# Start-up of the first token tile: PE-based scaling and transpose for two token blocks, an identity-matrix input, and a retimed opening load, fold and weight-split schedule

A Trainium2 kernel in Tile, reviewed for correctness before it was run.

## The reference

~~~python
import math
import jax, jax.numpy as jnp
from jax import lax
import numpy as np
D_MODEL = 1024
BATCH = 1
SEQ = 4096
DEPTH = 1
D_MIX = D_MODEL
D_ATTN = D_MIX // 2
D_POOL = D_MIX - D_ATTN
HEAD_DIM = 64
N_Q_HEADS = D_ATTN // HEAD_DIM
N_KV_HEADS = 2
Q_PER_KV = N_Q_HEADS // N_KV_HEADS
D_KV = N_KV_HEADS * HEAD_DIM
WINDOW = 128
BLOCK = 128
N_BUCKETS = 32
MAX_DISTANCE = 128
POOL_WINDOWS = (2, 4, 8, 16)
N_POOL_GROUPS = len(POOL_WINDOWS)
POOL_GROUP = D_POOL // N_POOL_GROUPS
D_IN = 2 * D_ATTN + 2 * D_KV + 2 * D_POOL
EPS = 1e-6
NEG = -1e30
kernel_name = "hymba_bidir_swa_pool_hybrid"
def rmsnorm(x, g):
    xf = x.astype(jnp.float32)
    y = xf * lax.rsqrt(jnp.mean(xf * xf, axis=-1, keepdims=True) + EPS)
    return (y * g.astype(jnp.float32)).astype(x.dtype)
def t5_bucket(rel):
    nb = N_BUCKETS // 2
    max_exact = nb // 2
    ret = jnp.where(rel > 0, nb, 0)
    n = jnp.abs(rel)
    nf = jnp.maximum(n, 1).astype(jnp.float32)
    large = max_exact + (jnp.log(nf / max_exact) / math.log(MAX_DISTANCE / max_exact)
                         * (nb - max_exact)).astype(jnp.int32)
    large = jnp.minimum(large, nb - 1)
    return ret + jnp.where(n < max_exact, n, large)
def banded_attention(q, k, v, rel_bias, sink):
    B, S = q.shape[0], q.shape[1]
    nb = S // BLOCK
    qb = q.reshape(B, nb, BLOCK, N_KV_HEADS, Q_PER_KV, HEAD_DIM)
    pad = ((0, 0), (BLOCK, BLOCK), (0, 0), (0, 0))
    kp = jnp.pad(k, pad).reshape(B, nb + 2, BLOCK, N_KV_HEADS, HEAD_DIM)
    vp = jnp.pad(v, pad).reshape(B, nb + 2, BLOCK, N_KV_HEADS, HEAD_DIM)
    kw = jnp.concatenate([kp[:, :-2], kp[:, 1:-1], kp[:, 2:]], axis=2)
    vw = jnp.concatenate([vp[:, :-2], vp[:, 1:-1], vp[:, 2:]], axis=2)
    scale = HEAD_DIM ** -0.5
    s = jnp.einsum('bnqkgd,bnskd->bnkgqs', qb, kw).astype(jnp.float32) * scale
    qi = jnp.arange(BLOCK)[:, None]
    kj = jnp.arange(3 * BLOCK)[None, :]
    rel = (kj - BLOCK) - qi
    bias = rel_bias.astype(jnp.float32)[t5_bucket(rel)]
    bias = jnp.transpose(bias, (2, 0, 1)).reshape(N_KV_HEADS, Q_PER_KV, BLOCK, 3 * BLOCK)
    key_pos = jnp.arange(nb)[:, None] * BLOCK - BLOCK + jnp.arange(3 * BLOCK)[None, :]
    valid = (jnp.abs(rel) <= WINDOW)[None] & ((key_pos >= 0) & (key_pos < S))[:, None, :]
    s = jnp.where(valid[None, :, None, None], s + bias[None, None], NEG)
    sk = sink.astype(jnp.float32).reshape(1, 1, N_KV_HEADS, Q_PER_KV, 1, 1)
    m = jnp.maximum(jnp.max(s, axis=-1, keepdims=True), sk)
    p = jnp.exp(s - m)
    p = p / (jnp.sum(p, axis=-1, keepdims=True) + jnp.exp(sk - m))
    o = jnp.einsum('bnkgqs,bnskd->bnqkgd', p.astype(v.dtype), vw)
    return o.reshape(B, S, N_Q_HEADS * HEAD_DIM)
def multiscale_pool(u, pool_w, pool_scale):
    B, S, _ = u.shape
    uf = u.astype(jnp.float32)
    c = jnp.concatenate([jnp.zeros((B, 1, D_POOL), jnp.float32), jnp.cumsum(uf, axis=1)], axis=1)
    t = jnp.arange(S)
    outs = []
    for gi, w in enumerate(POOL_WINDOWS):
        left = w // 2
        right = w - 1 - left
        lo = jnp.maximum(t - left, 0)
        hi = jnp.minimum(t + right + 1, S)
        sl = slice(gi * POOL_GROUP, (gi + 1) * POOL_GROUP)
        cg = c[..., sl]
        mean = (cg[:, hi] - cg[:, lo]) / (hi - lo).astype(jnp.float32)[None, :, None]
        outs.append(mean - uf[..., sl])
    y = jnp.stack(outs, axis=2)
    y = jnp.einsum('bsgc,gcd->bsgd', y, pool_w.astype(jnp.float32)).reshape(B, S, D_POOL)
    return (y * pool_scale.astype(jnp.float32)).astype(u.dtype)
def setup_inputs(seed: int = 0) -> dict:
    key = jax.random.key(seed)
    ks = jax.random.split(key, 10)
    f32 = jnp.float32
    x = jax.random.normal(ks[0], (BATCH, SEQ, D_MODEL), f32)
    pre_norm_g = 1.0 + 0.05 * jax.random.normal(ks[1], (DEPTH, D_MODEL), f32)
    w_in = jax.random.normal(ks[2], (DEPTH, D_MODEL, D_IN), f32) * D_MODEL ** -0.5
    rel_bias = 0.5 * jax.random.normal(ks[3], (N_BUCKETS, N_Q_HEADS), f32)
    attn_sink = 0.5 * jax.random.normal(ks[4], (DEPTH, N_Q_HEADS), f32)
    pool_w = jax.random.normal(ks[5], (DEPTH, N_POOL_GROUPS, POOL_GROUP, POOL_GROUP), f32) * POOL_GROUP ** -0.5
    pool_scale = 1.0 + 0.1 * jax.random.normal(ks[6], (DEPTH, D_POOL), f32)
    w_out = jax.random.normal(ks[7], (DEPTH, D_MIX, D_MODEL), f32) * D_MIX ** -0.5
    post_norm_g = 1.0 + 0.05 * jax.random.normal(ks[8], (DEPTH, D_MODEL), f32)
    return {"x": x, "pre_norm_g": pre_norm_g, "w_in": w_in, "rel_bias": rel_bias,
            "attn_sink": attn_sink, "pool_w": pool_w, "pool_scale": pool_scale,
            "w_out": w_out, "post_norm_g": post_norm_g}
def reference(x, pre_norm_g, w_in, rel_bias, attn_sink, pool_w, pool_scale, w_out, post_norm_g):
    B, S, _ = x.shape
    splits = [D_ATTN, D_ATTN + D_KV, D_ATTN + 2 * D_KV,
              2 * D_ATTN + 2 * D_KV, 2 * D_ATTN + 2 * D_KV + D_POOL]
    for l in range(DEPTH):
        h = rmsnorm(x, pre_norm_g[l])
        proj = jnp.einsum('bsd,de->bse', h, w_in[l])
        q, k, v, g_a, u_p, g_p = jnp.split(proj, splits, axis=-1)
        q = q.reshape(B, S, N_Q_HEADS, HEAD_DIM)
        k = k.reshape(B, S, N_KV_HEADS, HEAD_DIM)
        v = v.reshape(B, S, N_KV_HEADS, HEAD_DIM)
        a = banded_attention(q, k, v, rel_bias, attn_sink[l]) * jax.nn.silu(g_a)
        p = multiscale_pool(u_p, pool_w[l], pool_scale[l]) * jax.nn.silu(g_p)
        mixed = jnp.einsum('bse,ed->bsd', jnp.concatenate([a, p], axis=-1), w_out[l])
        x = x + rmsnorm(mixed, post_norm_g[l])
    return x
_drawn_inputs = setup_inputs
def setup_inputs(seed=0):
    import zlib
    import numpy as np
    out = dict(_drawn_inputs(seed))
    spreads = {}
    factors = {'attn_sink': 8.0}
    for name, (base, spread) in spreads.items():
        noise = np.random.default_rng([zlib.crc32(name.encode()), seed]).standard_normal(out[name].shape)
        drawn = base * np.exp(spread * noise) if base else spread * noise
        out[name] = __import__('jax').numpy.asarray(drawn.astype(out[name].dtype))
    for name, factor in factors.items():
        out[name] = (out[name] * factor).astype(out[name].dtype)
    return out
~~~

## The kernel before

This version passed the check below.

Parts that the change does not touch are left out, as marked.

~~~python
from contextlib import ExitStack
import numpy as np
import concourse.bass as bass
import concourse.tile as tile
from concourse import mybir
from concourse._compat import with_exitstack
F32 = mybir.dt.float32
F16 = mybir.dt.float16
BF16 = mybir.dt.bfloat16
I32 = mybir.dt.int32
AF = mybir.ActivationFunctionType
ALU = mybir.AluOpType
PSUM = bass.MemoryType.PSUM
DRAM = bass.MemoryType.DRAM
P = 128
S = 4096
D = 1024
KT = D // P
T = 512
NM = S // T
NB = S // P
BPM = T // P
NH = 8
PT_BUFS = 3
QH = 64
PN_BUFS = 2
QR = 32
NK = 2 * P + QR
NC = 3 * P + 1
BW = 3 * P + 2
W_BUFS = 6
EPS = 1e-6
NEG = -1e30
NF = 4 * P
FR = 32
A_GP, A_GA, A_U = 0, 4, 8
B_K, B_V, B_Q = 0, 1, 2
SB = 12
O11, O12, O21, O22, OT1, OT2, OT4, OT3 = range(8)
HK = KT // 2
UT = 2 * P
NU = S // UT
H_SCALE = 2.0**9
HALF = 2 * P
X_SQ = 1.0 / (D**0.5 * H_SCALE)
W_SCALE = 2.0**14
QKV_EVAC = 2.0**-13
UP_EVAC = 2.0**-35
GA_SCALE = 2.0**-35
P_SCALE = 2.0**14
@with_exitstack
def hybrid_layer(ctx: ExitStack, tc, io, out):
    nc = tc.nc
    ctx.enter_context(nc.allow_low_precision("float16 pairs that carry a float32"))
    const = ctx.enter_context(tc.tile_pool(name="const", bufs=1))
    comm = ctx.enter_context(tc.tile_pool(name="comm", bufs=2))
    dram = ctx.enter_context(tc.tile_pool(name="dram", bufs=1, space=DRAM))
    gemm = ctx.enter_context(tc.tile_pool(name="gemm", bufs=1, space=PSUM))
    banks = [0]
    def bank(name):
        banks[0] += 1
        return gemm.tile([P, T], F32, name=name, tag=f"acc{banks[0] % 3}")
    g_pre = const.tile([P, KT], F32, name="g_pre")
    nc.sync.dma_start(g_pre, io["g_pre"])
    mhalf = const.tile([P, 1], F32, name="mhalf")
    nc.vector.memset(mhalf, -0.5)
    raw = const.tile([P, W_BUFS, D], F32, name="raw")
    yflat = const.tile([P, NH * BW + D], F32, name="ybig")
    ybig = yflat[:, : 4 * D].rearrange("p (s d) -> p s d", s=4)
    xt = const.tile([P, 3, 2, 2, HK, HALF], F16, name="xt")
    raw16 = raw.rearrange("p s d -> p (s d)").bitcast(F16)
    wa = const.tile([P, 3, 2, 7 * HK, HALF], F16, name="wa")
    wa_rows = wa.rearrange("p q a (s k) c -> p (q a) s (k c)", s=7)
# ... lines 74 to 80 left out
    sc = const.tile([P, 18], F32, name="sc")
    isc = const.tile([P, 18], F32, name="isc")
    cg = const.tile([P, 8], F32, name="cg")
    usc = const.tile([P, 4], F32, name="usc")
    cga = const.tile([P, 2], F32, name="cga")
    invc = const.tile([P, NH], F32, name="invc")
    negc = const.tile([P, NH], F32, name="negc")
    nsink = const.tile([P, NH], F32, name="nsink")
    rowsc = const.tile([P, KT], F32, name="rowsc")
    sigma = const.tile([P, 1], F32, name="sigma")
    epss = const.tile([P, 1], F32, name="epss")
    psc = const.tile([P, 4], F32, name="psc")
# ... lines 93 to 106 left out
    FIRST = {
# ... lines 108 to 110 left out
    f_row = dram.tile([NH, 512], F32, name="f_row")
    f_scr = dram.tile([NH, FR + 1, NF], F32, name="f_scr")
    x_scr = dram.tile([NU, P, 2, 2, HK, HALF], F16, name="x_scr")
    rs_scr = dram.tile([NM, T], F32, name="rs_scr")
    yp_scr = dram.tile([NB, P, 4, P], F32, name="yp_scr")
    ga_scr = dram.tile([NB, P, 4, P], F32, name="ga_scr")
    w_scr = dram.tile([8, P, 2, HK, 512], F16, name="w_scr")
    kv_scr = dram.tile([8, P, 2, 512], F16, name="kv_scr")
    wq_scr = dram.tile([8, P, 2, 2, 512], F16, name="wq_scr")
    y_scr = dram.tile([NM, 2, P, 2, 2, HK, HALF], F16, name="y_scr")
    def load_wo(o):
        nc.sync.dma_start(wo[o], w_scr[o].rearrange("p w (h k) c -> p w h k c", h=2))
    def scale_pow(dst, n2, floor, top, op=ALU.add):
        m2 = comm.tile([P, 1], F32, name="m2", tag="m2")
        nc.vector.tensor_reduce(out=m2, in_=n2, axis=mybir.AxisListType.X, op=op)
        m3 = comm.tile([P, 1], F32, name="m3", tag="m3")
# ... lines 127 to 129 left out
        m4 = comm.tile([P, 1], F32, name="m4", tag="m4")
# ... lines 131 to 146 left out
    with ExitStack() as actx:
        pa = actx.enter_context(tc.tile_pool(name="pa", bufs=2))
        pa1 = actx.enter_context(tc.tile_pool(name="pa1", bufs=1))
        psa = actx.enter_context(tc.tile_pool(name="psa", bufs=2, space=PSUM))
        ones16 = pa1.tile([P, P], BF16, name="ones16")
        nc.vector.memset(ones16, 1.0)
        ones32 = pa1.tile([P, P], F32, name="ones32")
        nc.vector.memset(ones32, 1.0)
        cbig = pa1.tile([P, 8, T], F32, name="cbig")
        edge = pa1.tile([P, 4, 16], F32, name="edge")
        pw = pa1.tile([P, 4, P], F32, name="pw")
        wsq = pa1.tile([P, 18], F32, name="wsq")
        osq = pa1.tile([P, KT], F32, name="osq")
        raw_free, c_free = list(range(W_BUFS)), list(range(8))
        def c_get():
            return c_free.pop(0)
        E = mybir.EngineType
        now = [0.0]
        plan = []
        def due(t, fn, *args):
            plan.append((t, len(plan), fn, args))
        x_p, rs_t = {}, {}
        def first_use():
            nc.scalar.activation(pa1.tile([P, 1], F32, name="dummya"), mhalf, AF.Silu)
        def x_load(b):
            nc.sync.dma_start(ybig[:, b], io["x"][b * P : (b + 1) * P, :])
        def x_square(b, eng=None, src=None):
            junk = pa.tile([P, D], BF16, name=f"jk{b}", tag="sq")
            m, i = divmod(b, BPM)
            if i == 0:
                rs_t[m] = pa.tile([P, 2, BPM], F32, name=f"ssq{m}", tag="ssq")
            acc = rs_t[m][:, 0, i : i + 1]
            src = ybig[:, b] if src is None else src
            if eng is None:
                nc.scalar.activation(junk, src, AF.Square, scale=X_SQ, accum_out=acc)
# ... lines 182 to 184 left out
                    op0=ALU.mult, op1=ALU.add, accum_out=acc,
                )
        def x_scale(m, i, n=1):
            s, r = rs_t[m][:, 0, i : i + n], rs_t[m][:, 1, i : i + n]
            nc.gpsimd.tensor_scalar(
                out=s, in0=s, scalar1=D * EPS * X_SQ**2, scalar2=None, op0=ALU.add
            )
            nc.gpsimd.tensor_tensor(
                out=r, in0=s, in1=mhalf if n == 1 else mhalf.to_broadcast([P, n]), op=ALU.pow
            )
        def x_pair(b):
            return (
                cbig[:, 2 * b : 2 * b + 2].rearrange("p a d -> p (a d)").bitcast(F16)
                .rearrange("p (s a d) -> p s a d", s=2, a=2)
            )
        def x_high(b):
            nc.scalar.activation(
                x_pair(b)[:, :, 0], ybig[:, b].rearrange("p (s d) -> p s d", s=2), AF.Copy,
                scale=rs_t[0][:, 1, b : b + 1],
            )
        def x_low(b):
            p = x_pair(b)
            nc.vector.scalar_tensor_tensor(
                out=p[:, :, 1], in0=ybig[:, b].rearrange("p (s d) -> p s d", s=2),
                scalar=rs_t[0][:, 1, b : b + 1], in1=p[:, :, 0], op0=ALU.mult, op1=ALU.subtract,
            )
        def x_turn(b):
            h, i = divmod(b, 2)
            nc.sync.dma_start(
                xt[:, h].rearrange("p s a k t -> p (s a k) t")[:, :, i * P : (i + 1) * P],
                x_pair(b).rearrange("p s a d -> p (s a d)"), transpose=True,
            )
        XB, WB, YB = (2, 1, 0), (0, 2, 1), (1, 0, 2)
        xn_t, rb_t = {}, {}
        def couple(m, name):
            if m == 0:
                return xt[:, "XW".index(name)]
            return xt[:, {"X": XB, "Z": XB, "W": WB, "Y": YB}[name][(m - 1) % 3]]
        Y11, Y12, Y21, Y22 = range(4)
        PLACE = {
# ... lines 225 to 227 left out
        def x_nat(b):
            xn_t[b] = pa.tile([P, D], F32, name=f"xn{b}", tag="xn")
            nc.sync.dma_start(xn_t[b], io["x"][b * P : (b + 1) * P, :])
        def x_nat_square(b):
            x_square(b, None, xn_t.pop(b))
        def rs_row(m):
            nc.sync.dma_start(rs_scr[m].rearrange("(b p) -> p b", p=P), rs_t[m][:, 1])
        def rs_spread(m):
            rb_t[m] = pa1.tile([P, T], F32, name=f"rb{m}", tag="rb")
# ... lines 237 to 239 left out
        def y_view(i):
            return ybig[:, i].rearrange("p (k t) -> p k t", k=HK)
        def y_load(m, i):
            h, s = divmod(i, 2)
            t0 = m * T + h * HALF
            nc.sync.dma_start(
                y_view(i),
                io["xT"][s * 512 : s * 512 + 512, t0 : t0 + HALF].rearrange(
                    "(k p) t -> p k t", p=P
                ),
# ... lines 250 to 256 left out
        def x_hi(m, name):
            c, w, i = PLACE[name]
            nc.scalar.copy(couple(m, c)[:, w, 0], y_view(i))
        def x_lo(m, name, eng=nc.vector):
            c, w, i = PLACE[name]
            o = couple(m, c)
            eng.tensor_tensor(out=o[:, w, 1], in0=y_view(i), in1=o[:, w, 0], op=ALU.subtract)
        def x_sum(name, eng=nc.vector):
            o, a, b, op = {
                "S1": (Y22, Y21, Y22, ALU.add), "S3": (Y21, Y11, Y21, ALU.subtract),
                "S2": (Y11, Y22, Y11, ALU.subtract), "S4": (Y12, Y12, Y11, ALU.subtract),
            }[name]
            eng.tensor_tensor(out=ybig[:, o], in0=ybig[:, a], in1=ybig[:, b], op=op)
        def x_store(m, h):
            if m and h:
                nc.sync.dma_start(x_scr[2 * m + 1][:, 1], couple(m, "W")[:, 1])
            else:
# ... lines 274 to 280 left out
        gg = pa.tile([P, KT, P], BF16, name="gg", tag="yt")
        gb = g_pre.rearrange("p (k o) -> p k o", o=1).to_broadcast([P, KT, P])
        def raw_get(key):
            w_t[key] = raw_free.pop(0)
            return raw[:, w_t[key]]
        def raw_of(key):
# ... lines 287 to 293 left out
        def raw_put(key, ready=False):
            if w_t[key] >= W_BUFS:
                i = 2 * (w_t.pop(key) - W_BUFS)
                c_free.extend((i, i + 1))
                return
            raw_free.insert(0 if ready else len(raw_free), w_t.pop(key))
            if raw_wait:
                raw_load(*raw_wait.pop(0))
        def raw_load(key, src):
            if raw_free:
# ... lines 304 to 308 left out
        def w_load_c(si, i):
            w_t[si] = W_BUFS + i
            nc.sync.dma_start(raw_of(si), io["w_a"][si].rearrange("p k c -> p (k c)"))
        def gain_square():
            nc.vector.tensor_tensor(out=gg, in0=gb, in1=gb, op=ALU.mult)
        def w_fold(si, eng=nc.vector):
            eng.tensor_tensor(out=raw_k(si), in0=raw_k(si), in1=gb, op=ALU.mult)
        def w_fold_act(si, part):
            for k in range(4 * part, 4 * part + 4):
                nc.scalar.activation(
                    raw_k(si)[:, k], raw_k(si)[:, k], AF.Copy, scale=g_pre[:, k : k + 1]
                )
        def u_load(j):
            raw_load(("u", j), io["w_uT"][j])
        def u_prod(j, half, spare=0):
            wt = raw_of(("u", j))
            pp = (
                gemm.tile([P, 4, P], F32, name=f"wup{j}_{half}", tag="acc0") if spare
                else psa.tile([P, 4, P], F32, name=f"wup{j}_{half}", tag="wup", bufs=3)
# ... lines 328 to 342 left out
        def w_square_raw(si):
            t = pa.tile([P, 2, T], F32, name=f"sq{si}", tag="gp", bufs=3)
# ... lines 345 to 348 left out
        def w_norm_raw(si, of):
            first = of not in n2_t
            if first:
                n2_t[of] = psa.tile([P, 2, P], F32, name=f"n2_{of}", tag="n2")
# ... lines 353 to 358 left out
        def w_square(si):
            junk = pa.tile([P, D], BF16, name=f"wj{si}", tag="sq")
            nc.scalar.activation(junk, raw_of(si), AF.Square, accum_out=wsq[:, si : si + 1])
        def norm_prod(name, rhs):
            n2_t[name] = psa.tile([P, KT], F32, name=f"n2_{name}", tag="n2")[:, : rhs.shape[1]]
# ... lines 364 to 368 left out
        def w_scale(si):
            scale_pow(sc[:, si : si + 1], n2_t.pop(si), 1e-20, W_SCALE)
        def pair_scale(s1):
            n2 = n2_t.pop(s1)
            if len(n2.shape) == 3:
# ... lines 374 to 379 left out
        def w_scaled(si):
            nc.vector.reciprocal(isc[:, si : si + 1], sc[:, si : si + 1])
        def pair_scaled(s1):
            nc.vector.reciprocal(isc[:, s1 : s1 + 3 : 2], sc[:, s1 : s1 + 3 : 2])
        def pair_gate(s1):
            nc.vector.tensor_scalar(
                out=cg[:, s1 : s1 + 3 : 2], in0=isc[:, s1 : s1 + 3 : 2], scalar1=1.0 / H_SCALE,
# ... lines 387 to 461 left out
        KV = "kv"
# ... lines 463 to 495 left out
        def row_load():
            row_t["b"] = pa1.tile([32, NH], F32, name="rbias")
            nc.sync.dma_start(row_t["b"], io["rel_bias"])
            row_t["o"] = pa.tile([32, 512], F32, name="onehot", tag="yt")
            nc.sync.dma_start(row_t["o"], io["onehot"])
        def row_prod():
            row_t["p"] = psa.tile([NH, 512], F32, name="fp", tag="wup", bufs=3)
            nc.tensor.matmul(row_t["p"], row_t["b"], row_t["o"], start=True, stop=True)
        def row_keep():
            row_t["s"] = pa.tile([NH, 512], F32, name="fs", tag="yt")
# ... lines 506 to 513 left out
        def small_loads():
            row_t["sk"] = pa1.tile([P, NH], F32, name="sk")
# ... lines 516 to 519 left out
            row_t["m"] = pa1.tile([P, 3 * P], F32, name="mask")
# ... lines 521 to 585 left out
        def out_square(k):
            junk = pa.tile([P, D], BF16, name=f"oj{k}", tag="sq")
# ... lines 588 to 651 left out
        def u_tile(m, n):
            if (m, n) not in u_t:
                u_t[m, n] = pa.tile([P, 2, T + 16], F32, name=f"u{m}_{n}", tag="u", bufs=3)
            return u_t[m, n]
        def g_tile(m, n):
            if (m, n) not in g_t:
                g_t[m, n] = pa.tile([P, 2, T], F32, name=f"gp{m}_{n}", tag="gp", bufs=3)
            return g_t[m, n]
        def ga_tile(*key):
            if key not in s_t:
                s_t[key] = pa.tile(
# ... lines 663 to 693 left out
        def pool_tile(m, j):
# ... lines 695 to 698 left out
            for lv in range(j + 1):
                n -= 1 << lv
                nxt = pa.tile([P, T + 16], F32, name=f"ws{m}_{j}_{lv}", tag="ws")
# ... lines 702 to 716 left out
            if m == NM - 1 and j > 1:
                t = pa.tile([P, D], F32, name=f"yt{m}_{j}", tag="xn")[:, :T]
            else:
                t = pa.tile([P, T], F32, name=f"yt{m}_{j}", tag="yt")
# ... lines 721 to 790 left out
        QU, QP, QG = 2, 0, 1
        STEPS = (
# ... lines 793 to 796 left out
        def product(m, op, q):
            name, slot, what = STEPS[op]
            if what == "p1":
                acc_t[m, q, "a"] = gemm.tile([P, 2, HALF], F32, name=f"ch{m}_{q}", tag=f"acc{q}")
            elif what == "c11":
                acc_t[m, q, "b"] = psa.tile(
                    [P, 2, HALF], F32, name=f"pb{m}_{q}", tag="wup", bufs=3
                )
            elif what == "c22":
                acc_t[m, q, "a"] = gemm.tile([P, 2, HALF], F32, name=f"cl{m}_{q}", tag=f"acc{q}")
# ... lines 807 to 811 left out
            for k, wi, xi in term_order(HK):
                for c in range(2):
                    nc.tensor.matmul(
                        acc[:, c], wa[:, q, wi, slot * HK + k, c * P : (c + 1) * P], x[:, xi, k, :],
                        start=(fresh and n == 0), stop=(n > 3 * 2 * HK - 3),
                        skip_group_check=True,
                    )
                    n += 1
        def flat(acc):
            return acc.rearrange("p c t -> p (c t)")
        def keep(m, q, what):
            c_t[m, q, what] = c_get()
            nc.scalar.copy(cbig[:, c_t[m, q, what]], flat(acc_t[m, q, "a"]))
        def dest(m, q, n, h):
            hs = slice(HALF * h, HALF * h + HALF)
# ... lines 827 to 831 left out
        def join(m, q, b, part, n, h):
# ... lines 833 to 836 left out
            if q == QU:
                c_free.append(c_t.pop((m, q, part)))
        def silus(m, q, n, h, src):
            for i in range(2):
# ... lines 841 to 844 left out
        def gates(m, q, part, n, h):
            silus(m, q, n, h, cbig[:, c_t[m, q, part]].rearrange("p (c t) -> p c t", c=2))
            c_free.append(c_t.pop((m, q, part)))
        def direct_u(m):
            nc.scalar.copy(dest(m, QU, 1, 0), acc_t[m, QU, "a"])
        def direct_gates(m, q):
            silus(m, q, 1, 0, acc_t[m, q, "a"])
        ga_bank = {}
        def plain_ga(m, n, h):
            ga_bank[n, h] = acc = (
                psa.tile([P, 2, HALF], F32, name=f"pg{n}{h}", tag="wup", bufs=3) if n
                else gemm.tile([P, 2, HALF], F32, name=f"pg{n}{h}", tag=f"acc{QG}")
            )
            i = 0
            for w in range(2):
                x = couple(m, "XW"[h])[:, w]
                for k, wi, xi in term_order(HK):
                    for c in range(2):
                        nc.tensor.matmul(
                            acc[:, c],
                            wa[:, QG, wi, (2 * n + w) * HK + k, c * P : (c + 1) * P],
                            x[:, xi, k, :], start=(i == 0), stop=(i > 3 * 2 * KT - 3),
                            skip_group_check=True,
                        )
                        i += 1
        def plain_gates(m, n, h):
            silus(m, QG, n, h, ga_bank[n, h])
        def ga_store(m, n, h):
            s = s_t.pop((m, n, h))
            b0 = m * BPM + 2 * h
            for b in range(2):
# ... lines 876 to 879 left out
        def after(m, op, q, t):
# ... lines 881 to 897 left out
            if q == QU:
                if h == 0:
                    due(t + 0.8, u_edges, m, n)
                    if m == 1 and n:
                        pooling(0, 2, t + 6.0)
                        pooling(0, 3, t + 13.9)
                    elif m:
                        pooling(m - 1, 2 * n, t + (1.0 if n else 3.5))
                        pooling(m - 1, 2 * n + 1, t + (3.9 if n else 6.0))
                elif m == NM - 1:
                    pool_last(m, n, t)
        SLOT = 5.2
        PT = 2.62
        OP = 3 * PT
        MACRO = 7 * OP
        for t, b in ((0.0, 0), (0.1, 1), (0.3, 2), (0.4, 3)):
            due(t, x_load, b)
        for t, si in ((0.2, 0), (0.25, 2), (12.1, 1), (12.2, 3)):
            due(t, w_load, si, io["w_a"][si])
        due(0.5, lambda: nc.sync.dma_start(pw, io["pool_w"].rearrange("j p c -> p j c")))
        due(0.6, u_load, 0)
        due(0.7, u_load, 2)
        for b, (s, c, h, l) in enumerate(
            ((4.7, 5.95, 7.05, 8.15), (5.95, 7.1, 8.15, 9.4), (11.4, 12.5, 15.0, 16.4),
             (12.5, 13.6, 17.3, 18.0))
        ):
            due(s, x_square, b, nc.vector if b == 0 else None)
            due(c, x_scale, 0, b)
            due(h, x_high, b)
            due(l, x_low, b)
            due(l + 1.25, x_turn, b)
        due(0.5, first_use)
        due(2.0, gain_square)
        for si, s, n, f, h, l in (
            (0, 9.25, 10.4, 11.2, 13.8, 15.1), (2, 10.3, 11.5, 13.9, 16.1, 18.9),
        ):
            due(s, w_square_raw, si)
            due(n, w_norm_raw, si, 0)
            due(f, w_fold, si)
            due(h, w_high, si)
            due(l, w_low, si)
        due(12.7, pair_scale, 0)
        due(12.9, pair_scaled, 0)
        due(20.9, pair_gate, 0)
        due(20.0, row_load)
        for n, j in enumerate((0, 2)):
            for half in range(2):
                due(11.8 + 0.1 * (2 * n + half), u_prod, j, half, n and half)
                due(20.2 + 0.7 * (2 * n + half), u_fold, j, half)
        due(36.0, row_prod)
        due(37.5, row_keep)
        due(45.0, row_store)
        for t, si, i in (
            (16.3, 0, 0), (17.7, 0, 1), (19.0, 2, 0), (20.4, 2, 1), (21.7, 0, 2), (23.0, 2, 2),
            (24.4, 0, 3), (25.7, 2, 3),
        ):
            due(t, mm_block, si, i)
        after0(0, 25.7)
        after0(2, 27.0)
        c_free[:] = []
        def c_free_all():
            c_free[:] = range(4)
        due(21.5, c_free_all)
        def pair_split(s1, t):
            due(t, pair_norm, s1)
            due(t + 0.4, pair_scale, s1)
            due(t + 1.1, pair_scaled, s1)
            for i, si in enumerate((s1, s1 + 2)):
                due(t + 1.4 + 1.2 * i, w_high, si)
                due(t + 2.6 + 1.3 * i, w_low, si)
            if s1 < A_U:
                due(t + 5.3, pair_gate, s1)
        def t_first(s1, t):
            due(t, t_sums, s1)
# ... lines 972 to 978 left out
        def both(j, t, d=1.9):
            for i in range(2):
                for half in range(2):
                    due(t + d * i, u_prod, j + 2 * i, half)
                    due(t + 1.1 + 0.9 * half + d * i, u_fold, j + 2 * i, half)
        def tile0(si, t):
            due(t, mm, si)
            after0(si, t + SLOT)
            return t + SLOT
        due(17.0, w_fold, 1, nc.gpsimd)
        due(19.6, w_square, 1)
        due(19.1, w_fold, 3, nc.gpsimd)
        due(21.7, w_square, 3)
        pair_split(1, 23.0)
        due(24.5, w_square, 8)
        due(27.0, w_square, 10)
        t = tile0(1, 27.1)
        t_first(0, 29.0)
        due(31.0, u_load, 1)
        due(31.1, u_load, 3)
        t = tile0(3, t)
        t_last(0, 34.0)
        due(34.9, w_fold, 4)
        due(t + 1.3, w_square, 4)
        due(t + 4.4, w_fold, 6)
        due(t + 5.7, w_square, 6)
        pair_split(8, t)
# ... lines 1006 to 1016 left out
        t_first(8, t - 1.5)
        due(t + 2.5, w_fold, 5)
        due(t + 3.8, w_square, 5)
        due(t - 1.0, w_load, 5, io["w_a"][5])
        due(t + 3.0, w_load, 7, io["w_a"][7])
        pair_split(4, t - 0.1)
        t = tile0(11, t)
        t_last(8, t + 4.0)
        due(t + 0.5, w_fold, 7)
        due(t + 1.8, w_square, 7)
        t = tile0(4, t)
# ... lines 1028 to 1036 left out
        def x_loads(m, *ts):
            for i, (a, b) in enumerate(ts):
                due(a, x_nat, m * BPM + i)
                due(b, x_nat_square, m * BPM + i)
            due(ts[-1][1] + 1.3, x_scale, m, 0, BPM)
            due(ts[-1][1] + 3.3, rs_row, m)
        x_loads(1, (27.0, 33.0), (28.0, 35.0), (36.0, 42.0), (37.0, 44.0))
# ... lines 1044 to 1052 left out
        due(t1 + 6.0, x_store, 1, 1)
        for i, name in enumerate(("S1", "S3", "S2", "S4")):
            due(t1 + 4.0 + 1.25 * i, x_sum, name)
        cast(1, "S2", t1 + 9.0)
# ... lines 1057 to 1067 left out
        def macro_x(m, t, op, s21, s4, s3, ys):
# ... lines 1069 to 1086 left out
            due(op(6) + 6.0, x_store, m + 1, 1)
            for i, name in enumerate(("S1", "S3", "S2", "S4")):
                due(T0[m + 1] - (0.8 if m == 1 else 2.86) + 1.25 * i, x_sum, name)
        def x_ahead(m, t, spread=50.0):
# ... lines 1091 to 1096 left out
        def kv_level():
            k, v = SB + B_K, SB + B_V
            lev = n2_t["lev"] = comm.tile([P, 1], F32, name="lev", tag="lev")
# ... lines 1100 to 1102 left out
        def kv_even():
            w = raw_of(SB + B_V)
            nc.scalar.activation(w, w, AF.Copy, scale=n2_t.pop("lev"))
        def kv_pair():
            k, v = SB + B_K, SB + B_V
            at_(1, 15.0, w_load, v, io["w_b"][B_V])
            at_(1, 27.0, w_fold_act, v, 0)
            at_(1, 29.6, w_fold_act, v, 1)
            at_(5, 2.0, w_load, k, io["w_b"][B_K])
            at_(5, 29.0, w_load, v, io["w_b"][B_V])
            for t, si, part in ((9.5, k, 0), (12.1, k, 1), (35.6, v, 0), (38.2, v, 1)):
# ... lines 1114 to 1219 left out
    pb = ctx.enter_context(tc.tile_pool(name="pb", bufs=2, reuse_waits="tile"))
    pb1 = ctx.enter_context(tc.tile_pool(name="pb1", bufs=1, reuse_waits="tile"))
    ps_s = ctx.enter_context(tc.tile_pool(name="ps_s", bufs=1, space=PSUM, reuse_waits="tile"))
    ps_o = ctx.enter_context(tc.tile_pool(name="ps_o", bufs=1, space=PSUM, reuse_waits="tile"))
    RK = 3 * UT
    k_all = pb1.tile([P, 2, RK + UT], F16, name="k_all")
    wq_b.append(pb1.tile([P, 2, 2, HK, P], F16, name="wq_c"))
    p_all = pb1.tile([P, 4, BW], F32, name="p_all")
# ... lines 1228 to 1291 left out
    s_bank = [ps_s.tile([P, 2, 512], F32, name=f"s{i}") for i in range(2)]
# ... lines 1293 to 1322 left out
    def logits(b, half, i):
        nk, lo, j0 = columns(b), keys(b)[0] * P, 2 * half
        if i == 0:
            nm_t[b, half] = pb.tile([P, 4], F32, name=f"nm{b}_{half}", tag="nm")
            den_t[b, half] = pb.tile([P, 4], F32, name=f"den{b}_{half}", tag="den")
            rd_t[b, half] = pb.tile([P, 2, 4], F32, name=f"rd{b}_{half}", tag="rd")
# ... lines 1329 to 1371 left out
    def probs(b, half, i):
        nk = len(keys(b)) * P
        if i == ORDER[0]:
            pn_t[b, half] = pb.tile(
# ... lines 1376 to 1397 left out
    ORDER = (0, 2, 1, 3)
# ... lines 1399 to 1507 left out
    def proj_k(u, i):
        kv_t[u] = gemm.tile([P, 2, UT], F32, name=f"kv{u}", tag=f"acc{i}")
# ... lines 1510 to 1530 left out
    def rest_k(u):
        split_l(k_part(u, 0), k_part(u, 1), kv_t[u][:, 0])
    def again_k(u, eng=nc.gpsimd):
        if ru(u) and ru(u) * UT % RK == 0:
            eng.tensor_copy(k_all[:, :, RK:], k_all[:, :, :UT])
    def v_tile(u):
        v_t[u] = pb.tile([P, 2, 2, P], F16, name=f"vv{u}", tag="v", bufs=3)
# ... lines 1538 to 1543 left out
    KV_STEPS = {
# ... lines 1545 to 1548 left out
    def kv_product(m, what, bank, onto=None):
        name, slot = KV_STEPS[what]
        if onto is None:
            kv_t[m, "kv", what] = (
                ps_o.tile([P, UT], F32, name=f"k{what}_{m}", tag="o") if bank == "o"
                else gemm.tile([P, UT], F32, name=f"k{what}_{m}", tag=f"acc{bank}")
# ... lines 1555 to 1588 left out
    def high_v(u, m, src):
        v = vt_t[u] = pb.tile([P, 2, UT], F16, name=f"vt{u}", tag="vt", bufs=1)
# ... lines 1591 to 1602 left out
    def q_acc(key, bank):
        kv_t[key] = gemm.tile([P, 2, UT], F32, name="aq" + "_".join(map(str, key)), tag=f"acc{bank}")
# ... lines 1605 to 1620 left out
    def q_tile(u, half):
        q_t[u, half] = pb.tile([P, 2, 2, UT], F16, name=f"q{u}_{half}", tag=f"q{half}", bufs=1)
# ... lines 1623 to 1628 left out
    def keep_kq(u, half, m, i):
        nc.scalar.copy(q_tile(u, half)[:, 0], kq[m, i])
    def rest_kq(u, half, m, i, eng=nc.gpsimd):
        q = q_t[u, half]
        eng.tensor_tensor(out=q[:, 1], in0=kq.pop((m, i)), in1=q[:, 0], op=ALU.subtract)
# ... lines 1634 to 1638 left out
    def q_keep(m):
        kq[m, 1] = pb.tile([P, 2, UT], F32, name=f"kq1_{m}", tag="kq1", bufs=1)
        nc.scalar.mul(kq[m, 1], kv_t[m, "p1"], QKV_EVAC)
    def q_join(m, what, i, o):
        if o == 2 and what == "p5":
            kq[m, 2] = pb.tile([P, 2, UT], F32, name=f"kq2_{m}", tag="kq2", bufs=1)
# ... lines 1645 to 1657 left out
    def values_cut(b, bank):
        o_ps = ps_o.tile([P, 4, P], F32, name=f"o{b}", tag="o")
        p_ps = gemm.tile([P, 512], F32, name=f"ob{b}", tag=f"acc{bank}")
# ... lines 1661 to 1688 left out
    def values(b, bank=None):
# ... lines 1690 to 1693 left out
        o_ps = o_t[b] = ps_o.tile([P, 4, P], F32, name=f"o{b}", tag="o")
# ... lines 1695 to 1713 left out
    def gate_side(b, side):
        if side:
            at[b] = pb.tile([P, 4, P], F32, name=f"at{b}", tag="at")
# ... lines 1717 to 1722 left out
    def gate(b):
        if isinstance(o_t[b], tuple):
            return gate_side(b, 0)
        at[b] = pb.tile([P, 4, P], F32, name=f"at{b}", tag="at")
# ... lines 1727 to 1732 left out
    def high(u, name, f):
        if u:
            tag = {"12": "s1"}.get(name, name)
            y = pb.tile([P, 4, 2, P], F16, name=f"y{name}_{u}", tag=f"y{tag}", bufs=1)
# ... lines 1737 to 1740 left out
        nc.scalar.copy(y[:, :, 0], f(u))
    def low(u, name, f, eng=nc.gpsimd):
        y = y_t[u, name]
        eng.tensor_tensor(out=y[:, :, 1], in0=f(u), in1=y[:, :, 0], op=ALU.subtract)
# ... lines 1745 to 1757 left out
    def pool_in(u, i):
        yf[u, i] = pb.tile([P, 4, P], F32, name=f"yf{i}_{u}", tag=f"yf{i}", bufs=1)
        nc.sync.dma_start(yf[u, i], yp_scr[rb(2 * u + i)])
    def sum1(u):
        yf[u, 2] = pb.tile([P, 4, P], F32, name=f"s1_{u}", tag="s1", bufs=1)
        nc.vector.tensor_tensor(out=yf[u, 2], in0=a21(u), in1=a22(u), op=ALU.add)
    def sum3(u, eng=nc.gpsimd):
        eng.tensor_tensor(out=a21(u), in0=a11(u), in1=a22(u), op=ALU.subtract)
    def sum2(u):
# ... lines 1767 to 1778 left out
    LO, HI = slice(0, 512), slice(512, D)
    last_z = {}
    def last_product(i, name, o, c, first, part=slice(0, 512)):
        if first:
# ... lines 1783 to 1787 left out
            else:
                last_z[i, c, 0] = gemm.tile([P, part.stop], F32, name=f"z{i}{c}", tag=f"acc{n}")
# ... lines 1790 to 1799 left out
    QUARTERS = slice(0, 256), slice(256, 512)
# ... lines 1801 to 1805 left out
    def last_square(i, c, part=slice(0, 512)):
        n = part.stop - part.start
        junk = pb.tile([P, 512], BF16, name=f"jkz{i}{c}", tag="junk", bufs=1)
# ... lines 1809 to 1813 left out
    def last_mean():
        ss = ss_t[0]
        ms = rs_t["last"] = pb.tile([P, 1], F32, name="ms_last", tag="ms")
# ... lines 1817 to 1819 left out
    def last_root():
        ms = pb.tile([P, 1], F32, name="ms_root", tag="ms")
        nc.vector.tensor_tensor(out=ms, in0=ss_t[0][:, 4:5], in1=rs_t.pop("last"), op=ALU.add)
        rs_t[0, 1] = pb.tile([P, 1], F32, name="rs_last", tag="rs")
# ... lines 1824 to 1830 left out
    def product(u, name, o, tag, acc=None):
        y = y_t.pop((u, name))
        if acc is None:
            z_t[u, tag] = gemm.tile([P, 512], F32, name=f"m{name}_{u}", tag=f"acc{tag}")
# ... lines 1835 to 1842 left out
    def open_unit(u):
        if u > 1:
            mo_t[u] = [pb.tile([P, D], F32, name=f"mo{u}_0", tag="mo0", bufs=2)]
# ... lines 1846 to 1849 left out
        ss_t[u] = pb.tile([P, 5], F32, name=f"ss{u}", tag="ss")
# ... lines 1851 to 1853 left out
    def open_second(u):
        mo_t[u].append(pb.tile([P, D], F32, name=f"mo{u}_1", tag="mo1", bufs=1))
    def square(u, i, c, bank=None):
        junk = pb.tile([P, 512], BF16, name=f"jkb{u}_{i}{c}", tag="junk", bufs=1)
# ... lines 1858 to 1861 left out
    def gain11(u, bank=0):
        nc.vector.tensor_tensor(
            out=mo_t[u][0][:, LO], in0=z_t[u, bank], in1=gpost[:, LO], op=ALU.mult
        )
    def gain(u, i, cs, eng=nc.gpsimd):
        mo = mo_t[u][i][:, cs]
        eng.tensor_tensor(out=mo, in0=mo, in1=gpost[:, cs], op=ALU.mult)
# ... lines 1869 to 1876 left out
    def mean(u, i):
        ss = ss_t[u]
        ms = pb.tile([P, 1], F32, name=f"ms{u}_{i}", tag="ms")
# ... lines 1880 to 1883 left out
        rs_t[u, i] = pb.tile([P, 1], F32, name=f"rs{u}_{i}", tag="rs")
# ... lines 1885 to 1911 left out
    dummy = pb1.tile([P, 1], F32, name="dummy")
# ... lines 1913 to 1943 left out
    M, MK = 2.6, 1.3
# ... lines 1945 to 2155 left out
    V, G = nc.vector, nc.gpsimd
# ... lines 2157 to 2262 left out
    for i, c, t in ((0, 0, 48.5), (0, 1, 51.1), (1, 0, 53.7)):
        at_(t - 0.09, last_square, i, c)
        at_(t - 0.05, last_gain, i, c)
    ending(0, 0, 51.03, 53.5, True)
    for part, t in zip(QUARTERS, (55.0, 56.3)):
        at_(t - 0.09, last_square, 1, 1, part)
# ... lines 2269 to 2286 left out
    E = mybir.EngineType
    with tc.manual_schedule(engines={E.PE, E.DVE, E.Activation, E.Pool, E.SP}):
        for t, n, fn, args in sorted(plan, key=lambda s: s[:2]):
            fn(*args)
def math_sqrt(v):
    return float(v) ** 0.5
def _bucket_table():
    rel = np.arange(512) - 255
    n = np.abs(rel)
    nf = np.maximum(n, 1).astype(np.float32)
    large = 8 + (
        np.log(nf / np.float32(8)).astype(np.float32) / np.float32(np.log(16.0)) * np.float32(8)
    ).astype(np.int32)
    b = np.where(rel > 0, 16, 0) + np.where(n < 8, n, np.minimum(large, 15))
    return (np.arange(32)[:, None] == b[None, :]).astype(np.float32)
def _edge_table():
    t = np.concatenate([np.arange(8), np.arange(S - 8, S)])
    rows = []
    for w in (2, 4, 8, 16):
        left, right = w // 2, w - 1 - w // 2
        rows.append(w / (np.minimum(t + right + 1, S) - np.maximum(t - left, 0)))
    return np.asarray(rows, np.float32)
def kernel(x, pre_norm_g, w_in, rel_bias, attn_sink, pool_w, pool_scale, w_out, post_norm_g):
    import concourse.bacc as bacc
    from concourse.bass_utils import run_bass_kernel_spmd
    x2 = np.asarray(x).reshape(S, D)
    w = np.asarray(w_in).reshape(D, 2304)
    wo = np.asarray(w_out).reshape(D, D)
    def tiles(cols, n):
        return np.ascontiguousarray(cols.reshape(KT, P, n, P).transpose(2, 1, 0, 3))
    ga = w[:, 768:1280].reshape(D, 2, 4, 64).transpose(0, 2, 1, 3).reshape(D, 512)
    wq = w[:, :512].reshape(D, 2, 4, 64).transpose(0, 2, 1, 3).reshape(D, 512)
    wo_a = wo[:512].reshape(2, 4, 64, D).transpose(1, 0, 2, 3).reshape(512, D)
    key = np.arange(3 * P)[None, :] - P - np.arange(P)[:, None]
    arrays = {
        "x": np.ascontiguousarray(x2),
        "xT": np.ascontiguousarray(x2.T),
        "g_pre": np.ascontiguousarray(np.asarray(pre_norm_g).reshape(KT, P).T),
        "w_a": np.concatenate([tiles(w[:, 1792:2304], 4), tiles(ga, 4)], axis=0),
        "w_uT": np.ascontiguousarray(w[:, 1280:1792].T.reshape(4, P, D)),
        "w_b": tiles(np.concatenate([w[:, 512:640], w[:, 640:768], wq], axis=1), 6),
        "rel_bias": np.ascontiguousarray(np.asarray(rel_bias)),
        "sink": np.ascontiguousarray(np.asarray(attn_sink).reshape(NH)),
        "pool_w": np.ascontiguousarray(np.asarray(pool_w).reshape(4, P, P)),
        "pool_scale": np.ascontiguousarray(np.asarray(pool_scale).reshape(4, P).T),
        "w_out": np.concatenate([wo_a, wo[512:]], axis=0).reshape(KT, P, D),
        "g_post": np.ascontiguousarray(np.asarray(post_norm_g).reshape(D)),
        "onehot": _bucket_table(),
        "mask": np.where(np.abs(key) <= P, 0.0, NEG).astype(np.float32),
        "edge": _edge_table().reshape(64),
    }
    nc = bacc.Bacc("TRN2", target_bir_lowering=False, num_devices=1, dynamic_dma_scratch_size=1024)
    io = {
        n: nc.dram_tensor(f"in_{n}", a.shape, mybir.dt.from_np(a.dtype), kind="ExternalInput").ap()
        for n, a in arrays.items()
    }
    out = nc.dram_tensor("out_0", (S, D), F32, kind="ExternalOutput").ap()
    with tile.TileContext(nc, schedule_with_timeline_sim=True) as tc:
        hybrid_layer(tc, io, out)
    r = run_bass_kernel_spmd(nc, [{f"in_{n}": a for n, a in arrays.items()}], core_ids=[0])
    return r.results[0]["out_0"].reshape(1, S, D)
~~~

## The change

The change shortens the opening of the kernel, before the first projection matmuls. Token blocks 0 and 1 no longer go through a scaled fp16 split and a DMA transpose. A matmul against `eye` scaled by the row's inverse RMS turns and scales them into PSUM, and ScalarE and VectorE cut the result into its high and low fp16 parts in `xt`. Loads, weight folds, weight splits and the first four `mm_block` calls move earlier to use the time gained, and the `u_prod` products move later.

~~~diff
--- before.py
+++ after.py
@@ -60,9 +60,8 @@
     def bank(name):
         banks[0] += 1
         return gemm.tile([P, T], F32, name=name, tag=f"acc{banks[0] % 3}")
     g_pre = const.tile([P, KT], F32, name="g_pre")
-    nc.sync.dma_start(g_pre, io["g_pre"])
     mhalf = const.tile([P, 1], F32, name="mhalf")
     nc.vector.memset(mhalf, -0.5)
     raw = const.tile([P, W_BUFS, D], F32, name="raw")
     yflat = const.tile([P, NH * BW + D], F32, name="ybig")
@@ -190,8 +189,37 @@
                 out=s, in0=s, scalar1=D * EPS * X_SQ**2, scalar2=None, op0=ALU.add
             )
             nc.gpsimd.tensor_tensor(
                 out=r, in0=s, in1=mhalf if n == 1 else mhalf.to_broadcast([P, n]), op=ALU.pow
+            )
+        eye = pa1.tile([P, P], F32, name="eye")
+        xc_t = {}
+        def x_diagonal(b):
+            d = xc_t["d", b] = pa.tile([P, P], F32, name=f"xd{b}", tag="xd")
+            nc.gpsimd.tensor_scalar(
+                out=d, in0=eye, scalar1=rs_t[0][:, 1, b : b + 1], scalar2=None, op0=ALU.mult
+            )
+        def x_cross(b):
+            d = xc_t.pop(("d", b))
+            for half in range(2):
+                acc = xc_t[b, half] = (
+                    gemm.tile([P, 4, P], F32, name=f"xc{b}_{half}", tag="acc0") if b and half
+                    else psa.tile([P, 4, P], F32, name=f"xc{b}_{half}", tag="wup", bufs=3)
+                )
+                for k in range(HK):
+                    c0 = half * 512 + k * P
+                    nc.tensor.matmul(
+                        acc[:, k], ybig[:, b, c0 : c0 + P], d, start=True, stop=True
+                    )
+        def x_place(b, half, a):
+            h, i = divmod(b, 2)
+            return xt[:, h, half, a, :, i * P : (i + 1) * P]
+        def x_cross_high(b, half):
+            nc.scalar.copy(x_place(b, half, 0), xc_t[b, half])
+        def x_cross_low(b, half):
+            nc.vector.tensor_tensor(
+                out=x_place(b, half, 1), in0=xc_t.pop((b, half)), in1=x_place(b, half, 0),
+                op=ALU.subtract,
             )
         def x_pair(b):
             return (
                 cbig[:, 2 * b : 2 * b + 2].rearrange("p a d -> p (a d)").bitcast(F16)
@@ -909,47 +937,54 @@
         SLOT = 5.2
         PT = 2.62
         OP = 3 * PT
         MACRO = 7 * OP
-        for t, b in ((0.0, 0), (0.1, 1), (0.3, 2), (0.4, 3)):
+        for t, b in ((0.0, 0), (0.1, 1), (0.4, 2), (0.41, 3)):
             due(t, x_load, b)
-        for t, si in ((0.2, 0), (0.25, 2), (12.1, 1), (12.2, 3)):
+        due(0.15, lambda: nc.sync.dma_start(g_pre, io["g_pre"]))
+        due(0.35, lambda: nc.sync.dma_start(eye, io["eye"]))
+        for t, si in ((0.2, 0), (0.25, 2), (0.7, 1), (0.71, 3)):
             due(t, w_load, si, io["w_a"][si])
         due(0.5, lambda: nc.sync.dma_start(pw, io["pool_w"].rearrange("j p c -> p j c")))
         due(0.6, u_load, 0)
-        due(0.7, u_load, 2)
-        for b, (s, c, h, l) in enumerate(
-            ((4.7, 5.95, 7.05, 8.15), (5.95, 7.1, 8.15, 9.4), (11.4, 12.5, 15.0, 16.4),
-             (12.5, 13.6, 17.3, 18.0))
-        ):
-            due(s, x_square, b, nc.vector if b == 0 else None)
-            due(c, x_scale, 0, b)
+        due(0.65, u_load, 2)
+        due(0.5, first_use)
+        due(2.0, gain_square)
+        for b, s, t in ((0, 4.9, 7.4), (1, 6.3, 9.4)):
+            due(s, x_square, b, None if b else nc.vector)
+            due(s + 1.2, x_scale, 0, b)
+            due(s + 1.3, x_diagonal, b)
+            due(t, x_cross, b)
+            for half in range(2):
+                due(t + 2.2 + 0.6 * half, x_cross_high, b, half)
+                due(t + 2.8 + 0.7 * half, x_cross_low, b, half)
+        for b, s, h, l in ((2, 9.3, 12.9, 14.9), (3, 12.9, 15.9, 17.0)):
+            due(s, x_square, b, None if b > 2 else nc.vector)
+            due(s + 1.2, x_scale, 0, b)
             due(h, x_high, b)
             due(l, x_low, b)
             due(l + 1.25, x_turn, b)
-        due(0.5, first_use)
-        due(2.0, gain_square)
         for si, s, n, f, h, l in (
-            (0, 9.25, 10.4, 11.2, 13.8, 15.1), (2, 10.3, 11.5, 13.9, 16.1, 18.9),
+            (0, 7.4, 8.5, 7.0, 11.9, 13.1), (2, 8.5, 9.5, 8.2, 14.1, 16.0),
         ):
             due(s, w_square_raw, si)
             due(n, w_norm_raw, si, 0)
             due(f, w_fold, si)
             due(h, w_high, si)
             due(l, w_low, si)
-        due(12.7, pair_scale, 0)
-        due(12.9, pair_scaled, 0)
-        due(20.9, pair_gate, 0)
+        due(10.6, pair_scale, 0)
+        due(10.7, pair_scaled, 0)
+        due(18.9, pair_gate, 0)
         due(20.0, row_load)
         for n, j in enumerate((0, 2)):
             for half in range(2):
-                due(11.8 + 0.1 * (2 * n + half), u_prod, j, half, n and half)
+                due(17.5 + 0.1 * (2 * n + half), u_prod, j, half, n and half)
                 due(20.2 + 0.7 * (2 * n + half), u_fold, j, half)
         due(36.0, row_prod)
         due(37.5, row_keep)
         due(45.0, row_store)
         for t, si, i in (
-            (16.3, 0, 0), (17.7, 0, 1), (19.0, 2, 0), (20.4, 2, 1), (21.7, 0, 2), (23.0, 2, 2),
+            (12.5, 0, 0), (13.7, 0, 1), (15.0, 2, 0), (16.4, 2, 1), (21.7, 0, 2), (23.0, 2, 2),
             (24.4, 0, 3), (25.7, 2, 3),
         ):
             due(t, mm_block, si, i)
         after0(0, 25.7)
@@ -984,11 +1019,11 @@
         def tile0(si, t):
             due(t, mm, si)
             after0(si, t + SLOT)
             return t + SLOT
-        due(17.0, w_fold, 1, nc.gpsimd)
+        due(17.0, w_fold, 1)
         due(19.6, w_square, 1)
-        due(19.1, w_fold, 3, nc.gpsimd)
+        due(18.2, w_fold, 3)
         due(21.7, w_square, 3)
         pair_split(1, 23.0)
         due(24.5, w_square, 8)
         due(27.0, w_square, 10)
@@ -2333,8 +2368,9 @@
         "g_post": np.ascontiguousarray(np.asarray(post_norm_g).reshape(D)),
         "onehot": _bucket_table(),
         "mask": np.where(np.abs(key) <= P, 0.0, NEG).astype(np.float32),
         "edge": _edge_table().reshape(64),
+        "eye": np.eye(P, dtype=np.float32),
     }
     nc = bacc.Bacc("TRN2", target_bir_lowering=False, num_devices=1, dynamic_dma_scratch_size=1024)
     io = {
         n: nc.dram_tensor(f"in_{n}", a.shape, mybir.dt.from_np(a.dtype), kind="ExternalInput").ap()
~~~

## The check

The check is the build for the chip, then a run in the instruction-level simulator with its race detector on. The run must end, and the outputs must be finite and agree with the reference within bounds. The ways it can end:

A. it passes
B. a data race: two accesses to the same memory (SBUF, PSUM or DRAM) that nothing orders, a PSUM bank conflict among them
C. a semaphore race: a wait that different increments can meet, or an increment or clear that is not ordered with a wait and can change what the wait sees
D. deadlock or hang: instructions wait on each other for ever, whether the build finds the cycle, the simulator stops, or the run times out
E. NaN or inf turns up in an output or on the way
F. wrong values: finite, but they differ from the reference by more than the check allows
G. a read of memory that was never written or still holds another tile's data, or an access out of bounds
H. the build refuses the kernel: no space, an operand or instruction that the hardware rules do not allow, or a check of the builder such as low-precision accumulation
I. the chip stops the program with an error

## The review, before the run

The plan runs as `for t, n, fn, args in sorted(plan, ...)`. The due times are therefore the trace order, and Tile derives its dependencies from that order. A consumer traced before its producer gets no wait. It reads old bytes, and the producer is held behind it as a write-after-read.

**Least trusted place: `mm_block` against `w_low`.**
- The new tuples are `(0, 7.4, 8.5, 7.0, 11.9, 13.1)` and `(2, 8.5, 9.5, 8.2, 14.1, 16.0)`. This gives `w_high(0)` 11.9, `w_low(0)` 13.1, `w_high(2)` 14.1, `w_low(2)` 16.0.
- The products are `(12.5, 0, 0), (13.7, 0, 1), (15.0, 2, 0), (16.4, 2, 1)`.
- `mm_block(0, 0)` at 12.5 is traced before `w_low(0)` at 13.1. `mm_block(2, 0)` at 15.0 is traced before `w_low(2)` at 16.0.
- Before the change the order held: `w_low(0)` 15.1 then 16.3, and `w_low(2)` 18.9 then 19.0. `pair_split(1, 23.0)` also keeps it: its lows fall at 25.6 and 26.9, before `tile0(1, 27.1)`.
- The body of `mm_block` is not shown. Its spacing of about 1.34 µs equals 24 matmuls of 128 columns at about 56 ns, the warm gap in the Trainium skill, "TensorE: Matmul & The Clock Gate". That is eight k-tiles times three terms, so the low-weight term belongs to the block.
- `wa` is a `const` tile. Its high half is written at 11.9, so the tile already has a slot and the build has little reason to object. Its low half for slice 0 has no earlier writer visible.
- The simulator holds NaN there, and one NaN term poisons the accumulated gate columns of tokens 0–127. The same happens for slice 2.

**Weight norm.** `w_fold(0)` at 7.0 now precedes `w_square_raw(0)` at 7.4, so the squares already contain the gain before `gg` presumably weights them again. This shifts the squared norm behind `sc` by about the gain squared. `isc` is the reciprocal of the same `sc`, and the gain is near 1, so fp16 range and output should survive.

**New PE path, layout.** `acc[:, k]` is `ybig[:, b, c0:c0+P].T @ d`, giving feature rows and token columns with `c0 = half*512 + k*P`. `x_place` selects `xt[:, h, half, a, :, i*P:(i+1)*P]`, the (s a k) t order that `x_turn` wrote. Shapes agree at [P, 4, P]. Safe.

**PSUM.** Each `xc` tile is 512 fp32, one bank. Four single-shot `start=True, stop=True` matmuls use disjoint columns, so clearing flags loses nothing. The Trainium skill's "PSUM — Partial Sum Buffer" describes packed transposes the same way. `x_cross_low` has one PSUM input. Safe.

**Slots.** `wup` takes xc0_0, xc0_1 and xc1_0, with last reads at 10.2, 10.9 and 12.2. The next three users come at 17.5–17.7. `acc0` holds xc1_1 until 12.9, then wup2_1 at 17.8. No cycle.

**Order inside the new path.** For block 0: square 4.9, scale 6.1, diagonal 6.2, cross 7.4, highs 9.6 and 10.2, lows 10.2 and 10.9. For block 1 the last low is 12.9, before `mm_block(0, 1)` at 13.7. `eye` loads at 0.35. Safe.

**Blocks 2 and 3.** `x_scale` at 10.5 and 14.1 precedes `x_high` at 12.9 and 15.9. `x_turn` at 16.15 and 18.25 is earlier than before, so later reuse of `cbig` stays behind it. Safe.

**`raw` slots.** w0, w2, u0, u2, w1 and w3 fill exactly `W_BUFS = 6`, in the old order. Safe.

**`g_pre`.** It loads at 0.15. Its first visible reader is `gain_square` at 2.0, and `gb` is only a view. Safe.

**Space.** `eye` adds 512 B and `xd` 1 KiB per partition. SBUF is tight (`wa` alone is 84 KiB, and the DMA scratch is cut to 1024), so a refused build is possible.

**Races and semaphores.** All accesses go through tracked tiles, with no hand-written waits.

The low-weight order is not closed by any visible line. Whether it appears as NaN or as an uninitialised-read report depends on the simulator, and NaN fill favours the former.

A 0.15, B 0.02, C 0.01, D 0.03, E 0.51, F 0.05, G 0.16, H 0.06, I 0.01

Forecast: E

## The result

The version read memory that it had not written, or went out of bounds.

~~~text
RuntimeError: Attempt to read data for sbuf tensor wa_72 (id: 11) accessed memory that's uninitialized
~~~

## The repair

A later version passed the same check. Against the failing version:

~~~diff
--- before.py
+++ after.py
@@ -977,19 +977,19 @@
         due(20.0, row_load)
         for n, j in enumerate((0, 2)):
             for half in range(2):
                 due(17.5 + 0.1 * (2 * n + half), u_prod, j, half, n and half)
                 due(20.2 + 0.7 * (2 * n + half), u_fold, j, half)
         due(36.0, row_prod)
         due(37.5, row_keep)
         due(45.0, row_store)
         for t, si, i in (
-            (12.5, 0, 0), (13.7, 0, 1), (15.0, 2, 0), (16.4, 2, 1), (21.7, 0, 2), (23.0, 2, 2),
+            (13.2, 0, 0), (13.7, 0, 1), (16.1, 2, 0), (16.4, 2, 1), (21.7, 0, 2), (23.0, 2, 2),
             (24.4, 0, 3), (25.7, 2, 3),
         ):
             due(t, mm_block, si, i)
         after0(0, 25.7)
         after0(2, 27.0)
         c_free[:] = []
         def c_free_all():
             c_free[:] = range(4)
         due(21.5, c_free_all)
~~~

## Why

**The lines.** The splits and products at issue are queued with `due(t, fn, *args)`. The emitting loop that is printed, at the end of the kernel, is `for t, n, fn, args in sorted(plan, key=lambda s: s[:2])`; a loop of its own for this phase may lie in the lines left out. The due time thus sets the order in which these operations are traced, and Tile takes its dependencies from that order.

The change set the weight splits with `(0, 7.4, 8.5, 7.0, 11.9, 13.1), (2, 8.5, 9.5, 8.2, 14.1, 16.0)`. The last two numbers are the times of `w_high` and `w_low`. It set the first products with `(12.5, 0, 0), (13.7, 0, 1), (15.0, 2, 0), (16.4, 2, 1)`.

**Order of events.** The sorted times for the two slices are:

- slice 0: `w_high` 11.9, `mm_block(0, 0)` 12.5, `w_low` 13.1, `mm_block(0, 1)` 13.7;
- slice 2: `w_high` 14.1, `mm_block(2, 0)` 15.0, `w_low` 16.0, `mm_block(2, 1)` 16.4.

The products that run on later in the kernel read `wa[:, q, wi, ...]` with `wi` over the high and the low half. `mm_block` reads the same pair, as far as the message and the repair show. When `mm_block(0, 0)` is traced, the low half of slice 0 in `wa` has no writer, so no wait is made. `w_low(0)` is then ordered behind that read instead of ahead of it. The matmul reads never-written bytes of `wa`, and the simulator stops with "accessed memory that's uninitialized" for `wa_72`. Slice 2 repeats the mistake with 15.0 against 16.0.

The old schedule kept the order: 15.1 before 16.3, and 18.9 before 19.0.

**The repair.** It moves two numbers. `(13.2, 0, 0)` now follows `w_low(0)` at 13.1, and `(16.1, 2, 0)` follows `w_low(2)` at 16.0. Each low half is now traced as written before it is read, so Tile makes the matmul wait for it. This cures the fault and does not merely silence the check: the product uses the intended low weights, and the version passed the whole check, values included. `(13.7, 0, 1)` and `(16.4, 2, 1)` already lay behind their splits and are unchanged.

**What has nothing to do with it.** The repair leaves the rest of the change as it was: the `eye` input, `x_diagonal`, `x_cross`, the cuts into `xt`, the moved loads, and the fold placed before the squares. All of it passed with the repair. The risk of space raised in the review is thereby closed, and that of the weight norm as far as this check's inputs go.

**Not settled.** The message names the tensor, not the instruction or the half. By trace order `mm_block(0, 0)` comes first, but no run shows one of the two products repaired alone. The bodies of `mm_block` and `w_low` are left out above, so the exact slice read is inferred from the times and the repair.

## On a chip

It would do harm on a chip (not run): nothing orders the write before the read, so the matmul would take whatever bytes SBUF held as low weights. The first token block's gate columns for slices 0 and 2 could come out wrong or NaN, and nothing in the code shown would report it. This rests on the code's order; no run above shows a chip.

## The review in hindsight

The review named the cause but chose E instead of G. It laid `w_low(0)` at 13.1 against `mm_block(0, 0)` at 12.5, and 16.0 against 15.0, and found that the low half "has no earlier writer visible". Both pairs are exactly the ones the repair moves. Checking them against the old times is what decided it.

The flaw is the last step: "Whether it appears as NaN or as an uninitialised-read report depends on the simulator, and NaN fill favours the former." That assumed the read would be let through and the NaN carried on to an output. The finding was already a read of memory never written, and such a read comes before any NaN it could produce. The run shows the simulator refusing it at that point. No line of the kernel decides between the two reports, but the order of events speaks for the earlier one.

## What to carry to other kernels

Where due times are sorted into program order, a retiming can change the data flow. For every consumer that moves, or whose producer moves, list all its producers, each half of a split operand included, and compare the numbers again. Tile's own tracking orders a read behind writes traced before it, so a first read traced ahead of its first write gets no wait for that write. Such a read of a never-written part of an SBUF tile, by a plain matmul as here, is reported as uninitialised memory at the read itself, before any wrong value reaches an output.
